# A change to a kernel

A Trainium2 kernel in Tile. Each change is traced through the code before it is run; then its result is given, and at the end why.

## The inputs

From the reference program:

~~~python
D_MODEL = 1024
BATCH = 1
SEQ = 1024
DEPTH = 2
GRID_W = 64
CTX_LEN = 256
N_MIXERS = 4
EPS = 1e-6
ROPE_THETA = 10000.0
Q_BLOCK = 128
FNET_GROUPS = 8
FNET_GROUP_DIM = D_MODEL // FNET_GROUPS
DIFF_HEAD_DIM = 64
DIFF_HEADS = D_MODEL // (2 * DIFF_HEAD_DIM)
HGRN_EXPAND = 128
HGRN_HEADS = D_MODEL // HGRN_EXPAND
HGRN_HEAD_V = D_MODEL // HGRN_HEADS
HGRN_FORGET_DIM = HGRN_HEADS * HGRN_EXPAND
HGRN_CHUNK = 64
GQA_HEAD_DIM = 128
GQA_Q_HEADS = D_MODEL // GQA_HEAD_DIM
GQA_KV_HEADS = 2
GQA_GROUP = GQA_Q_HEADS // GQA_KV_HEADS
D_FF = -(-8 * D_MODEL // (3 * 256)) * 256
N_FNET_LAYERS = len(range(0, DEPTH, N_MIXERS))
N_DIFF_LAYERS = len(range(1, DEPTH, N_MIXERS))
N_HGRN_LAYERS = len(range(2, DEPTH, N_MIXERS))
N_GQA_LAYERS = len(range(3, DEPTH, N_MIXERS))
kernel_name = 'hybrid_interleaved_dit_trunk'
_drawn_inputs = setup_inputs
def setup_inputs(seed: int = 0) -> dict:
    key = jax.random.key(seed)
    ks = iter(jax.random.split(key, 32))
    D = D_MODEL
    def nrm(shape, scale):
        return jax.random.normal(next(ks), shape, jnp.float32) * scale
    def gain(shape):
        return 1.0 + nrm(shape, 0.05)
    return {
        'x': nrm((BATCH, SEQ, D), 1.0),
        'c': nrm((BATCH, D), 1.0),
        'ctx': nrm((BATCH, CTX_LEN, D), 1.0),
        'c_ctx': nrm((D,), 1.0),
        'w_ada': nrm((DEPTH, D, 6 * D), 0.5 * D ** -0.5),
        'b_ada': nrm((DEPTH, 6 * D), 0.02),
        'norm_gain': gain((DEPTH, 2, D)),
        'ffn_w_in': nrm((DEPTH, D, 2 * D_FF), D ** -0.5),
        'ffn_w_out': nrm((DEPTH, D_FF, D), D_FF ** -0.5),
        'fnet_w_out': nrm((N_FNET_LAYERS, D, D), D ** -0.5),
        'fnet_b_out': nrm((N_FNET_LAYERS, D), 0.02),
        'diff_w_in': nrm((N_DIFF_LAYERS, D, 3 * D), D ** -0.5),
        'diff_q_gain': gain((N_DIFF_LAYERS, 2, DIFF_HEAD_DIM)),
        'diff_k_gain': gain((N_DIFF_LAYERS, 2, DIFF_HEAD_DIM)),
        'diff_lambda': nrm((N_DIFF_LAYERS, 4, DIFF_HEAD_DIM), 0.1),
        'diff_subln_gain': gain((N_DIFF_LAYERS, 2 * DIFF_HEAD_DIM)),
        'diff_w_out': nrm((N_DIFF_LAYERS, D, D), D ** -0.5),
        'hgrn_w_in': nrm((N_HGRN_LAYERS, D, 5 * D), D ** -0.5),
        'hgrn_lower_bound': nrm((2, DEPTH, HGRN_FORGET_DIM), 1.0),
        'hgrn_norm_gain': gain((N_HGRN_LAYERS, HGRN_HEAD_V)),
        'hgrn_w_out': nrm((N_HGRN_LAYERS, D, D), D ** -0.5),
        'gqa_w_in': nrm((N_GQA_LAYERS, D, (GQA_Q_HEADS + 2 * GQA_KV_HEADS) * GQA_HEAD_DIM), D ** -0.5),
        'gqa_q_gain': gain((N_GQA_LAYERS, GQA_HEAD_DIM)),
        'gqa_k_gain': gain((N_GQA_LAYERS, GQA_HEAD_DIM)),
        'gqa_w_out': nrm((N_GQA_LAYERS, D, D), D ** -0.5),
    }
def setup_inputs(seed=0):
    import zlib
    import numpy as np
    out = dict(_drawn_inputs(seed))
    spreads = {}
    factors = {'fnet_b_out': 8.0,
     'diff_q_gain': 8.0,
     'diff_k_gain': 8.0,
     'diff_lambda': 4.231,
     'diff_subln_gain': 5.649}
    for name, (base, spread) in spreads.items():
        noise = np.random.default_rng([zlib.crc32(name.encode()), seed]).standard_normal(out[name].shape)
        drawn = base * np.exp(spread * noise) if base else spread * noise
        out[name] = __import__('jax').numpy.asarray(drawn.astype(out[name].dtype))
    for name, factor in factors.items():
        out[name] = (out[name] * factor).astype(out[name].dtype)
    return out
~~~

## The kernel

This version passes the check below. Parts that the changes do not touch are left out, as marked.

~~~python
import math
from contextlib import ExitStack
import numpy as np
import concourse.bass as bass
import concourse.tile as tile
from concourse import mybir
from concourse.masks import make_identity
F32 = mybir.dt.float32
F32R = mybir.dt.float32r
BF16 = mybir.dt.bfloat16
I32 = mybir.dt.int32
AF = mybir.ActivationFunctionType
ALU = mybir.AluOpType
AX = mybir.AxisListType
PSUM = bass.MemoryType.PSUM
DRAM = bass.MemoryType.DRAM
P = 128
D = 1024
NC = D // P
L = 1024
LC = 256
T = L + LC
DFF = 2816
NF = DFF // P
H = 8
HD = 64
EPS = 1e-6
LAM_INIT = 0.8 - 0.6 * math.exp(-0.3)
TGS = [(0, 512, 0), (512, 512, 0), (1024, 256, 1)]
def trunk(tc, a, dbg=None, stop=99):
    nc = tc.nc
    V, S, G, PE = nc.vector, nc.scalar, nc.gpsimd, nc.tensor
    es = ExitStack()
    cst = es.enter_context(tc.tile_pool(name="cst", bufs=1))
    dram = es.enter_context(tc.tile_pool(name="scratch", bufs=1, space=DRAM))
    def r32(ap):
        return ap.bitcast(F32)
    def mm3(out, wh, wl, mh, ml, start, stop):
        PE.matmul(out, wh, mh, start=start, stop=False)
        PE.matmul(out, wh, ml, start=False, stop=False)
        PE.matmul(out, wl, mh, start=False, stop=stop)
    def split(hl, src, lo_eng=None):
        S.activation(out=hl[:, 0], in_=src, func=AF.Copy)
        (lo_eng or V).tensor_tensor(out=hl[:, 1], in0=src, in1=r32(hl[:, 0]), op=ALU.subtract)
    def rsqrt_ops(y, v, t, steps=3):
        yi = y.bitcast(I32)
        V.tensor_scalar(yi, v.bitcast(I32), 1, None, op0=ALU.logical_shift_right)
# ... lines 48 to 50 left out
        for _ in range(steps):
# ... lines 52 to 68 left out
    def later(n, fn):
        pend.append([n, fn])
    def tick(n=1):
        for _ in range(n):
# ... lines 73 to 80 left out
    def flush():
        while pend:
# ... lines 83 to 90 stand in the diff
    ps = main.enter_context(tc.tile_pool(name="ps", bufs=8, space=PSUM, reuse_waits="tile"))
    wp = main.enter_context(tc.tile_pool(name="wp", bufs=8))
    sp = main.enter_context(tc.tile_pool(name="sp", bufs=4))
    up = main.enter_context(tc.tile_pool(name="up", bufs=1))
    turn = [0]
    def unit(k, dtype=F32R):
        return up.tile([P, 2, 512], dtype, name=f"un{k}", bufs=1)
    def bank():
        return ps.tile([P, 512], F32, name="ps")
    def u4():
        turn[0] += 1
        return unit((2, 3, 4, 16, 17)[turn[0] % 5])
    def u4a():
        return u4() if up5 is None else up5.tile([P, 2, 512], F32R, name="u4a", bufs=8)
    up5 = None
    def u2():
# ... lines 107 to 118 stand in the diff
            nc.sync.dma_start(raw, src)
# ... lines 120 to 125 stand in the diff
    fm = ph1.enter_context(tc.tile_pool(name="fm", bufs=1, side="right"))
    mo = fm.tile([P, 2, 4, 512], F32R, name="mo")
    me = fm.tile([P, 2, 2, 512], F32R, name="me")
    mc = fm.tile([P, 2, 2, 256], F32R, name="mc")
    cs = cst.tile([P, 2, P], F32, name="cs")
    PAIRS = (0, 2, 1, 3)
    xs_ = {}
    for n, i in enumerate(PAIRS):
        for h in range(2):
            xs_[i, h] = wbig("x0")
            nc.sync.dma_start(xs_[i, h], xl[(i + 4 * h) * P:(i + 4 * h + 1) * P, :])
        G.dma_start(mo[:, :, i], a["dfto"][:, i * P:(i + 1) * P, :].rearrange("s p k -> p s k"))
# ... lines 138 to 143 stand in the diff
    nc.sync.dma_start(rows1[8:16, :], a["c_ctx"].rearrange("(k p) -> k p", p=P))
    nc.sync.dma_start(rows1[16:112, :], a["b_ada"].rearrange("l (k p) -> (l k) p", p=P))
    nc.sync.dma_start(rows2[0:32, :], a["norm_gain"].rearrange("l m (k p) -> (l m k) p", p=P))
# ... lines 147 to 153 stand in the diff
    subln = vec[:, 152:153]
    mods = [cst.tile([P, 2, 48], F32, name=f"mods{l}") for l in range(2)]
    def vectors():
        pv = bank()
        PE.transpose(out=pv[:, 0:112], in_=rows1, identity=ident[:112, :112])
        PE.transpose(out=pv[:, 112:153], in_=rows2, identity=ident[:41, :41])
# ... lines 160 to 183 stand in the diff
        accs = {c: abuf(c) if abuf else wp.tile([P, 512], F32, name=f"acc{c}", bufs=1) for c in conds}
        ws = {}
        def araw(name):
            return wp.tile([P, 512], F32, name=name, tag="araw", bufs=2)
# ... lines 188 to 191 left out
        def fin():
            for c in conds:
                pt = bank()
                for j in range(4):
                    PE.transpose(out=pt[:, j * P:(j + 1) * P], in_=accs[c][:, j * P:(j + 1) * P], identity=ident)
                dst = mods[l][:, c, blk * 4:blk * 4 + 4]
                V.tensor_reduce(out=dst, in_=pt.rearrange("p (j d) -> p j d", j=4), axis=AX.X, op=ALU.add)
                V.tensor_tensor(out=dst, in0=dst, in1=bada[l][:, blk * 4:blk * 4 + 4], op=ALU.add)
        for ch in range(ahead):
            load(ch)
        for ch in range(NC):
# ... lines 203 to 221 left out
    def ada_chain(l, blks, dve=(), done=None):
        late = []
        def finish():
            blk, fin = late.pop()
            fin()
            if done:
                done(blk)
        for blk, conds, *kw in blks:
            n = 0
            for fin in ada_steps(l, blk, conds, dve, **(kw[0] if kw else {})):
                if fin:
                    late.append((blk, fin))
                    break
                n += 1
                if late and n == 5:
                    finish()
                yield True
            else:
                if done:
                    done(blk)
        while late:
            for _ in range(3):
                yield True
            finish()
    def pump(g, n):
        for _ in range(n):
            if next(g, "end") == "end":
                return
    def mod(l, c, kind):
        return mods[l][:, c, kind * 8:kind * 8 + 8]
    def amul(l, c, which):
        t = cst.tile([P, NC], F32, name=f"amul{l}{c}{which}")
        V.scalar_tensor_tensor(out=t, in0=mod(l, c, 1 + 3 * which), scalar=1.0, in1=gain[l][which],
                               op0=ALU.add, op1=ALU.mult)
        return t
    fds = {dh: [unit(8 * dh + k) for k in range(8)] for dh in range(2)}
    xcs = []
    for i in range(2):
        x = unit(16 + i, F32).rearrange("p s d -> p (s d)")
        nc.sync.dma_start(x, xc[i * P:(i + 1) * P, :])
# ... lines 262 to 274 stand in the diff
        ss = rs[nm]
        V.tensor_scalar(ss[:, 0], ss[:, 0], 1.0 / D, EPS, op0=ALU.mult, op1=ALU.add)
        yield
        yield from rsqrt_ops(ss[:, 1], ss[:, 0], ss[:, 2])
# ... lines 279 to 282 left out
        S.activation(out=xb, in_=xb, func=AF.Copy, scale=r[:, 1:2])
# ... lines 284 to 286 left out
        V.tensor_tensor(out=f, in0=xa, in1=xb, op=ALU.subtract)
        yield
        fo[i, dh] = fds[dh][i]
        S.activation(out=fo[i, dh][:, 0], in_=f, func=AF.Copy)
        G.tensor_tensor(out=xa, in0=xa, in1=xb, op=ALU.add)
        yield
        V.tensor_tensor(out=fo[i, dh][:, 1], in0=f, in1=r32(fo[i, dh][:, 0]), op=ALU.subtract)
# ... lines 294 to 308 left out
    def odd_mm(pt, i, dc):
        u = fo[i, dc // 4]
        dsl = slice((dc % 4) * P, (dc % 4 + 1) * P)
        mm3(pt, u[:, 0, dsl], u[:, 1, dsl], mo[:, 0, i], mo[:, 1, i], i == PAIRS[0], i == PAIRS[-1])
    def even_mm(dc):
        pt = bank()
# ... lines 315 to 323 left out
    def even_evac(dc, pt):
        u = ue[dc] = uslot(dc, 1)
        p3 = pt.rearrange("p (m k) -> p m k", m=2)
        hl = [u[:, s].rearrange("p (k m) -> p m k", m=2) for s in range(2)]
        S.activation(out=hl[0], in_=p3, func=AF.Copy)
        V.tensor_tensor(out=hl[1], in0=p3, in1=r32(hl[0]), op=ALU.subtract)
    def odd_evac(dc, pt):
        uo[dc] = uslot(dc, 0)
        split(uo[dc], pt)
    ada_sc = ada_pe(0, 1)
    half = []
    def own_buf(k):
        if not half:
            for u in (2, 3, 4, 16, 17):
# ... lines 338 to 347 stand in the diff
        run(fold(i, 0))
        if n == 0:
# ... lines 350 to 356 stand in the diff
            nx = PAIRS[n + 1]
            squares([xs_[nx, h] for h in range(2)], f"x{nx}")
# ... lines 359 to 381 stand in the diff
        for i in range(2):
            dsl = slice(dq * 256, (dq + 1) * 256)
            hl = fc[i, dq] = u2()
# ... lines 385 to 388 left out
    yts = {}
# ... lines 390 to 393 left out
        pt = bank()
# ... lines 395 to 400 left out
        S.activation(out=uc[:, 0], in_=pt[:, 0:256], func=AF.Copy, scale=sc)
        V.scalar_tensor_tensor(out=uc[:, 1], in0=pt[:, 0:256], scalar=sc, in1=r32(uc[:, 0]), op0=ALU.mult, op1=ALU.subtract)
        return uc
    def group_mats(dc):
        m = fm.tile([P, 2, 2, P], F32R, name="csa", bufs=2)
        sc = A1[0][:, dc:dc + 1]
        S.activation(out=m[:, 0], in_=cs, func=AF.Copy, scale=sc)
        V.scalar_tensor_tensor(out=m[:, 1], in0=cs, scalar=sc, in1=r32(m[:, 0]), op0=ALU.mult, op1=ALU.subtract)
        return m
# ... lines 410 to 416 stand in the diff
        pr = fm.tile([P, 512], F32, name="gp", bufs=2)
        p, q = pr[:, 0:257], pr[:, 257:512]
        S.activation(out=q, in_=pq[:, 1:256], func=AF.Copy)
        S.activation(out=p, in_=pp[:, 0:257], func=AF.Copy)
        pp = bank()
# ... lines 422 to 432 stand in the diff
        group(pp[:, 0:256], csu, 0, uc, slice(0, 256))
        group(pp[:, 256:512], csu, 1, uc, slice(0, 256))
        q = s2()
        S.activation(out=q[:, 1:128], in_=pp[:, 385:512], func=AF.Copy)
        yc = ycs[:, dc % 2]
        V.tensor_copy(yc[:, 0:129:128], pp[:, 0:129:128])
        V.tensor_tensor(out=yc[:, 1:128], in0=pp[:, 1:128], in1=q[:, 1:128], op=ALU.subtract)
        V.tensor_tensor(out=yc[:, 255:128:-1], in0=pp[:, 1:128], in1=q[:, 1:128], op=ALU.add)
        G.tensor_copy(y0[:, 1, dc:dc + 1], yc[:, 0:1])
        def rest():
# ... lines 443 to 452 stand in the diff
        for j in range(n // P):
            x = wbig("xr")
            nc.sync.dma_start(x, (xc if c else xl)[(0 if c else t0) + j * P:(0 if c else t0) + (j + 1) * P, :])
            xs.append(x)
# ... lines 457 to 475 stand in the diff
            V.tensor_scalar(sh[:, :, c], mod(0, c, 0), 16.0 if c else 32.0, None, op0=ALU.mult)
        pz = bank()
        for k in range(NC):
            PE.matmul(pz[:, 2 * k:2 * k + 2], cs[:, 0], sh[:, k], start=True, stop=True)
        V.tensor_tensor(out=y0, in0=y0, in1=pz[:, 0:16].rearrange("p (k c) -> p c k", c=2), op=ALU.add)
        hl = sp.tile([P, 2, 2, NC], F32R, name="y0hl", bufs=1)
        V.tensor_copy(hl[:, 0], y0)
        V.tensor_tensor(out=hl[:, 1], in0=y0, in1=r32(hl[:, 0]), op=ALU.subtract)
        for c in range(2):
# ... lines 485 to 506 stand in the diff
    XT = xp.tile([P, NC, T], F32, name="XT")
    xt = [XT[:, :, t0:t0 + n] for t0, n, _ in TGS]
    def xturn(g, xs):
        t0, n, c = TGS[g]
        for k in range(NC):
# ... lines 512 to 518 stand in the diff
        nt = n // P
        acc = sp.tile([P, 512], F32, name="nacc", bufs=1)[:, 0:n]
        for k in range(NC):
            xk = xt[g][:, k]
# ... lines 523 to 540 left out
        def apply(dg):
            rb = bank()[:, 0:n]
            PE.matmul(rb, ones, dg.rearrange("p j q -> p (j q)"), start=True, stop=True)
            for k in range(NC):
                tt = s2()[:, 0:n]
                V.scalar_tensor_tensor(out=tt, in0=xt[g][:, k], scalar=Am[:, k:k + 1], in1=rb,
                                       op0=ALU.mult, op1=ALU.mult)
                S.activation(out=hs[k][:, 0], in_=tt, func=AF.Identity, bias=sh[:, k:k + 1])
                V.scalar_tensor_tensor(out=hs[k][:, 1], in0=tt, scalar=sh[:, k:k + 1], in1=r32(hs[k][:, 0]),
# ... lines 550 to 559 stand in the diff
                t0, n, c = TGS[g]
                pt = bank()[:, 0:n]
                for k in range(NC):
                    ksl = slice((k % 4) * P, (k % 4 + 1) * P)
                    mm3(pt, wu[k // 4][:, 0, ksl], wu[k // 4][:, 1, ksl], ins(g, k)[:, 0], ins(g, k)[:, 1], k == 0, k == NC - 1)
                xs = xt[g][:, nn]
                V.scalar_tensor_tensor(out=xs, in0=pt, scalar=gmod[c][:, nn:nn + 1], in1=xs, op0=ALU.mult, op1=ALU.add)
                if g != gs[-1]:
                    tick()
            if each:
                each(nn)
            tick()
    def hunits(g):
        return [u2() if g == 2 else unit(8 + k if g else (5, 6, 7, 18, 19, 20, 0, 1)[k]) for k in range(NC)]
    g1 = [mod(0, c, 2) for c in range(2)]
    hs = {}
    ORD = (1, 0, 2)
# ... lines 577 to 584 stand in the diff
            xturn(0, xr[0])
            xr[2] = xload(2)
# ... lines 587 to 597 stand in the diff
        blocks = [tuple(range(2 * b, 2 * b + 2)) for b in range(NF // 2 - 1)] + [(NF - 2,), (NF - 1,)]
        acts = {}
        def win(f):
            return [[wload(a["ffn_w_in"][l, h * 512:(h + 1) * 512, c0:c0 + P].rearrange("(k p) n -> p k n", p=P))
# ... lines 602 to 622 left out
        def down(fs, wo, g):
            t0, n, c = TGS[g]
            for nn in range(NC):
# ... lines 626 to 630 left out
                xs = xt[g][:, nn]
# ... lines 632 to 634 left out
        for b, fs in enumerate(blocks[:-2]):
# ... lines 636 to 646 left out
            wo = wout(fs)
# ... lines 648 to 653 left out
        wo = None
        for g in last:
            gate_up(fb, wb, (g,))
            if wo is None:
                wo = wout((fa, fb))
            down((fa, fb), wo, g)
            after(g)
    xres = dram.tile([P, NC, L], F32, name="xres")
    h1 = {}
    A3 = {}
    def mods1(blk):
        if blk == 3:
            for c in range(2):
                A3[c] = amul(1, c, 0)
    ada1_ = ada_chain(1, [(blk, (0, 1) if blk < 4 else (0,)) for blk in range(12)], done=mods1)
    def pace(g):
        def step():
# ... lines 671 to 680 stand in the diff
        t0, n, c = TGS[g]
        if c == 0:
            nc.sync.dma_start(xres[:, :, t0:t0 + n], xt[g])
        h1[g] = hunits(g)
        norm_mod(g, A3[c], mod(1, c, 0), h1[g], d1={1: 4, 2: 4, 0: 3}[g], d2=1, pool=g != 1)
    ffn(0, ORD, hs, [mod(0, c, 5) for c in range(2)], ada1, after0, (1, 2, 0))
    if dbg and "XT0b" in dbg:
        nc.sync.dma_start(dbg["XT0b"], XT)
    kD = dram.tile([2 * H, P, T], F32, name="kD")
# ... lines 690 to 696 stand in the diff
        pt = bank()
        for k in range(NC):
            hk = h1[g][k]
            PE.matmul(pt, hk[:, 0, tsl], ws[k][:, 0], start=k == 0, stop=False)
            PE.matmul(pt, hk[:, 0, tsl], ws[k][:, 1], start=False, stop=False)
            PE.matmul(pt, hk[:, 1, tsl], ws[k][:, 0], start=False, stop=k == NC - 1)
# ... lines 703 to 709 stand in the diff
    ws = qkv_w(4)
    for t in (4, 5, 6, 7, 8, 9, 0, 1, 2, 3):
        while id(h1[2 if t > 7 else t // 4]) not in ready:
            tick()
        v_tile(t, 4, ws)
    flush()
    ph2.close()
    ph3 = ExitStack()
# ... lines 718 to 746 stand in the diff
        for i, t in enumerate(ts):
            xn, t1 = q2("xn"), q2("t1")
            V.tensor_tensor(out=xn.rearrange("p (b d) -> p b d", b=8), in0=pts[i].rearrange("p (b d) -> p b d", b=8),
                            in1=y[:, 8 * i:8 * i + 8].unsqueeze(2).broadcast_to([P, 8, HD]), op=ALU.mult)
            x4, t4 = (z.rearrange("p (b d) -> p b d", b=4) for z in (xn, t1))
            if t < 8:
                V.tensor_tensor(out=t4, in0=x4, in1=tabs[:, typ, 0, t].unsqueeze(1).broadcast_to([P, 4, P]), op=ALU.mult)
                G.tensor_tensor(out=x4, in0=x4, in1=tabs[:, typ, 1, t].unsqueeze(1).broadcast_to([P, 4, P]), op=ALU.mult)
                G.tensor_tensor(out=t1.rearrange("p (b s d) -> p b s d", b=8, s=2), in0=t1.rearrange("p (b s d) -> p b s d", b=8, s=2),
                                in1=xn.rearrange("p (b s d) -> p b s d", b=8, s=2)[:, :, ::-1, :], op=ALU.add)
# ... lines 757 to 783 stand in the diff
        for c in range(2):
            nc.sync.dma_start(r32(heads[h][0][c]), kD[2 * h + c])
    def load_q(h, qg):
        qsl = slice(qg * 512, (qg + 1) * 512)
        qs = kq.tile([P, 2, 2, 512], F32R, name="q")
        for c in range(2):
            src = qD[2 * h + c, :, qsl]
            nc.sync.dma_start(r32(qs[:, c, 0]), src)
# ... lines 792 to 798 stand in the diff
            flush()
            ph3.close()
            phq = ExitStack()
            kq = phq.enter_context(tc.tile_pool(name="kq", bufs=2, side="right", reuse_waits="tile"))
            load_k(0)
            load_q(0, 0)
# ... lines 805 to 811 stand in the diff
    pss = ph4.enter_context(tc.tile_pool(name="pss", bufs=2, space=PSUM, reuse_waits="tile"))
    pst = ph4.enter_context(tc.tile_pool(name="pst", bufs=2, space=PSUM, reuse_waits="tile"))
    lp = ap.tile([P, 4, HD], F32, name="lp", bufs=1)
    nc.sync.dma_start(lp.rearrange("p a b -> p (a b)"), a["diff_lambda"].rearrange("o a b -> o (a b)").broadcast_to([P, 4 * HD]))
    lpp = ap.tile([P, 2, HD], F32, name="lpp", bufs=1)
    V.tensor_tensor(out=lpp, in0=lp[:, 0:4:2], in1=lp[:, 1:4:2], op=ALU.mult)
    ls = cst.tile([P, 4], F32, name="ls")
    V.tensor_reduce(out=ls[:, 0:2], in_=lpp, axis=AX.X, op=ALU.add)
    S.activation(out=ls[:, 2:4], in_=ls[:, 0:2], func=AF.Exp)
    nlam = cst.tile([P, 1], F32, name="nlam")
    V.tensor_tensor(out=nlam, in0=ls[:, 3:4], in1=ls[:, 2:3], op=ALU.subtract)
    V.tensor_scalar(nlam, nlam, -LAM_INIT, None, op0=ALU.add)
    sg = cst.tile([P, 1], F32, name="sg")
# ... lines 825 to 831 stand in the diff
            nc.sync.dma_start(r32(vs[:, s]), vD[s, :, h * P:(h + 1) * P].rearrange("(t p) e -> p t e", p=P))
        heads[h].append(vs)
    def qk_units(h, qg):
        if (h, qg) not in queries:
# ... lines 836 to 842 left out
        wts = [None] * 4
        es_ = {}
# ... lines 845 to 848 left out
        def unit(j, c):
            jsl = slice(j * P, (j + 1) * P)
            col = lambda i: st[:, i, j:j + 1]
            sc = pss.tile([P, 2, 512], F32, name="sc")
            for bk in range(2):
                scores(sc[:, bk], c, jsl, slice(bk * 512, (bk + 1) * 512))
            if c == 0:
                ct[j] = pst.tile([P, 2, LC], F32, name="ct", bufs=1)
                for cc in range(2):
                    scores(ct[j][:, cc], cc, jsl, slice(L, T))
            e = ap.tile([P, T], F32, name=f"e{c}", bufs=NE[c])
            V.tensor_scalar(e[:, 0:L], sc.rearrange("p a b -> p (a b)"), -1.0, 3.0e38, op0=ALU.mult, op1=ALU.min, accum_out=col(c))
            V.tensor_scalar(e[:, L:T], ct[j][:, c], -1.0, col(c), op0=ALU.mult, op1=ALU.min, accum_out=col(4 + c))
            S.activation(out=e, in_=e, func=AF.Exp, scale=-1.0, bias=col(4 + c), accum_out=col(10 + c))
            es_[c] = e
# ... lines 864 to 869 stand in the diff
                    S.activation(out=es_[1], in_=es_[1], func=AF.Copy, scale=col(12))
                G.tensor_tensor(out=es_[0], in0=es_[0], in1=es_[1], op=ALU.add)
                wts[j] = es_[0]
        return [lambda j=j, c=c: unit(j, c) for j in range(4) for c in range(2)], st, wts
    posts = {}
    def post(h, qg, po, st):
# ... lines 876 to 880 left out
        S.activation(out=of, in_=po, func=AF.Copy)
        def p1():
            pt = pst.tile([P, 512], F32, name="pt")
# ... lines 884 to 897 left out
        def norm(qs):
# ... lines 899 to 901 left out
            for q in qs:
# ... lines 903 to 905 left out
                later(5 + q if both else 2, lambda q=q, on=on: p2(q, on))
        def p2(q, on):
            pt = pst.tile([P, 512], F32, name="pt")
# ... lines 909 to 915 stand in the diff
    groups = [(h, qg) for h in range(H) for qg in range(2)]
    stream = []
    info = {}
    def need(gi):
        if gi < len(groups) and gi not in info:
            units, st, wts = qk_units(*groups[gi])
            info[gi] = (st, wts)
            stream.extend(units)
    done = 0
# ... lines 925 to 934 left out
    def oproj0():
        w = a["diff_w_out"][0]
        os_ = []
        def osp(k):
            o = ap.tile([P, 2, 512], F32R, name="os", tag="e0" if k < 7 else "e1", bufs=NE[0] if k < 7 else NE[1])
            split(o, oT[0, k])
            os_.append(o)
        for k in range(7):
# ... lines 943 to 959 stand in the diff
            for k in range(NC):
                if k == 7 and nn == 0:
                    while (0, 7) not in oT:
# ... lines 963 to 965 left out
                mm3(pt, wu[k // 4][:, 0, ksl], wu[k // 4][:, 1, ksl], os_[k][:, 0], os_[k][:, 1], k == 0, k == NC - 1)
                if k == 3:
                    yield
# ... lines 969 to 975 stand in the diff
        st, wts = info[gi]
        vs = heads[h][1]
        po = pst.tile([P, 512], F32, name="po", bufs=1)
        for kt in range(10):
            pt = pst.tile([P, 512], F32, name="pt")
# ... lines 981 to 983 left out
            split(wt, pt)
            advance(8 * (gi + 1) + LEAD + (8 * (kt + 1) + 9) // 10)
            PE.matmul(po, vs[:, 0, kt], wt[:, 0], start=kt == 0, stop=False)
# ... lines 987 to 992 stand in the diff
    while next(op0, "end") != "end":
        tick()
    flush()
    if dbg and "oT" in dbg:
        for h in range(H):
# ... lines 998 to 1027 stand in the diff
        for j in range(n // P):
            tsl = slice(j * P, (j + 1) * P)
            o = wp.tile([P, 2, 512], F32, name="o", tag="raw2", bufs=2)
            for q in range(2):
                pt = bank()
                for k in range(4):
                    PE.transpose(out=pt[:, k * P:(k + 1) * P], in_=xt[g][:, q * 4 + k, tsl], identity=ident)
                (S.copy if q else V.tensor_copy)(out=o[:, q], in_=pt)
            nc.sync.dma_start(out[t0 + j * P:t0 + (j + 1) * P, :], o.rearrange("p a b -> p (a b)"))
# ... lines 1037 to 1042 stand in the diff
    def rnd(x):
        b = np.ascontiguousarray(x, dtype=np.float32).view(np.uint32).astype(np.uint64)
# ... lines 1045 to 1048 left out
def consts():
# ... lines 1050 to 1065 left out
    rope = np.stack([np.concatenate([co, co], 1), np.concatenate([si, -si], 1)]).astype(f32)
# ... lines 1067 to 1082 left out
~~~

## The check

Each version is built for the chip and then run in the instruction-level simulator with its race detector on. The run must end, and the outputs must be finite and agree with the reference within bounds. A version can fail by a data race, a semaphore race, a deadlock, NaN or inf, wrong values, a read of memory that it has not written, or a refusal by the build. The simulator fills memory that was never written with NaN and refuses most reads of bytes that still belong to an earlier tile. Tile gives a tile its slot at its first write; tiles of one tag take their slots in the order in which the code first writes them, while other ready work may be reordered; a deadlock over slots is found when the kernel is built.

## Change 1, to the kernel above

~~~diff
--- before.py
+++ after.py
@@ -83,8 +83,6 @@
             tick()
     ident = cst.tile([P, P], F32, name="ident")
     make_identity(nc, ident)
-    identr = cst.tile([P, P], F32R, name="identr")
-    V.tensor_copy(identr, ident)
     ones = cst.tile([P, P], F32, name="ones")
     V.memset(ones, 1.0)
     main = ExitStack()
@@ -107,12 +105,17 @@
         return up.tile([P, 2, 256], F32R, name="u2", bufs=10)
     def s2():
         return sp.tile([P, 512], F32, name="s2", bufs=4)
+    late = False
     def whl():
+        if late:
+            turn[0] += 1
+            return kq.tile([P, 2, 512], F32R, name="wo", tag=f"k{turn[0] % 2}") if turn[0] % 8 < 4 else \
+                wp.tile([P, 2, 512], F32R, name="whl", bufs=4)
         return wp.tile([P, 2, 512], F32R, name="whl", bufs=8)
     def wbig(name):
         return wp.tile([P, 1024], F32, name=name, tag="whl", bufs=8)
-    def wload(src, lo_eng=None):
-        raw = wp.tile([P, 512], F32, name="raw", bufs=3)
+    def wload(src, lo_eng=None, extra=False):
+        raw = wp.tile([P, 512], F32, name="raw", tag="araw" if extra else "raw", bufs=2 if extra else 3)
         if len(src.shape) == 3:
             nc.sync.dma_start(raw.rearrange("p (a b) -> p a b", a=src.shape[1]), src)
         else:
@@ -120,6 +123,8 @@
         w = whl()
         split(w, raw, lo_eng)
         return w
+    def out_units(w, n):
+        return [wload(w[h * 512:(h + 1) * 512, n * P:(n + 1) * P].rearrange("(k p) n -> p k n", p=P)) for h in range(2)]
     xl = a["x"].rearrange("o t d -> (o t) d")
     xc = a["ctx"].rearrange("o t d -> (o t) d")
     ph1 = ExitStack()
@@ -138,6 +143,7 @@
         if n % 2:
             j = n // 2
             G.dma_start(me[:, :, j], a["dfte"][:, j * P:(j + 1) * P, :].rearrange("s p k -> p s k"))
+    nc.sync.dma_start(cs, a["dftg"].rearrange("m p k -> p m k"))
     rows1 = fm.tile([112, P], F32, name="rows1")
     rows2 = fm.tile([41, P], F32, name="rows2")
     nc.sync.dma_start(rows1[0:8, :], a["c"].rearrange("o (k p) -> (o k) p", p=P))
@@ -147,7 +153,10 @@
     nc.sync.dma_start(rows2[32:40, :], a["fnet_b_out"].rearrange("o (k p) -> (o k) p", p=P))
     nc.sync.dma_start(rows2[40:41, :], a["diff_subln_gain"])
     vec = cst.tile([P, 153], F32, name="vec")
-    cond = cst.tile([P, NC, 2], F32, name="cond")
+    cond = cst.tile([P, NC, 32], F32, name="cond")
+    V.memset(cond, 0.0)
+    quarters = cst.tile([P, 2], F32, name="quarters")
+    V.tensor_reduce(out=quarters, in_=ident.rearrange("p (j c) -> p c j", j=4)[:, 0:2], axis=AX.X, op=ALU.add)
     bada = [vec[:, 16:64], vec[:, 64:112]]
     gain = [[vec[:, 112 + 16 * l + 8 * m:120 + 16 * l + 8 * m] for m in range(2)] for l in range(2)]
     fnet_b = vec[:, 144:152]
@@ -160,24 +169,29 @@
         V.tensor_copy(vec, pv[:, 0:153])
         S.activation(out=cond[:, :, 0], in_=vec[:, 0:8], func=AF.Silu)
         S.activation(out=cond[:, :, 1], in_=vec[:, 8:16], func=AF.Silu)
-    def ada_pe(l, half):
-        pp = bank(), bank()
+    def ada_pe(l, half, buf=None):
+        ms = []
         n = 0
-        for ch in range(NC):
-            for q in range(2):
-                w = wp.tile([P, 512], F32, name="wada", tag="raw" if n % 5 < 3 else "araw", bufs=3 if n % 5 < 3 else 2)
-                n += 1
-                c0 = half * 1024 + q * 512
-                nc.sync.dma_start(w, a["w_ada"][l, ch * P:(ch + 1) * P, c0:c0 + 512])
-                PE.matmul(pp[q][0:2, :], cond[:, ch, :], w, start=ch == 0, stop=ch == NC - 1)
+        for q in range(2):
+            pp = bank()
+            c0 = half * 1024 + q * 512
+            for c4 in range(0, NC, 4):
+                ws = []
+                for ch in range(c4, c4 + 4):
+                    w = buf(n % 8) if buf else \
+                        wp.tile([P, 512], F32, name="wada", tag="raw" if n % 5 < 3 else "araw", bufs=3 if n % 5 < 3 else 2)
+                    n += 1
+                    nc.sync.dma_start(w, a["w_ada"][l, ch * P:(ch + 1) * P, c0:c0 + 512])
+                    ws.append(w)
+                for j, w in enumerate(ws):
+                    PE.matmul(pp[32 * j:32 * j + 32, :], cond[:, c4 + j, :], w, start=c4 == 0, stop=c4 == 4)
                 yield
-        ms = [s2() for _ in range(2)]
-        for q in range(2):
-            V.tensor_copy(ms[q][0:2, :], pp[q][0:2, :])
+            ms.append(s2())
+            V.tensor_copy(ms[q], pp)
         yield
         pt = bank()
         for k in range(8):
-            PE.transpose(out=pt[:, 2 * k:2 * k + 2], in_=ms[k // 4][0:2, (k % 4) * P:(k % 4 + 1) * P], identity=ident[0:2, 0:2])
+            PE.matmul(pt[:, 2 * k:2 * k + 2], ms[k // 4][:, (k % 4) * P:(k % 4 + 1) * P], quarters, start=True, stop=True)
         V.tensor_tensor(out=mods[l][:, :, half * 8:half * 8 + 8], in0=pt[:, 0:16].rearrange("p (k c) -> p c k", c=2),
                         in1=bada[l][:, half * 8:half * 8 + 8].unsqueeze(1).broadcast_to([P, 2, 8]), op=ALU.add)
     def ada_steps(l, blk, conds, dve, wbuf=None, abuf=None, ahead=1, lag=2):
@@ -262,13 +276,12 @@
         xcs.append(x)
         if i == 0:
             G.dma_start(mc, a["dftc"].rearrange("s (i p) k -> p s i k", p=P))
-            nc.sync.dma_start(cs, a["dftg"].rearrange("m p k -> p m k"))
     rs = {}
-    def squares(xs, nm):
+    def squares(xs, nm, tag="nacc"):
         n = len(xs)
         ss = cst.tile([P, 3, n], F32, name=f"ss{nm}")
         for j, x in enumerate(xs):
-            junk = sp.tile([P, 1024], BF16, name="junk", tag="nacc", bufs=1)
+            junk = sp.tile([P, 1024], BF16, name="junk", tag=tag, bufs=1 if tag == "nacc" else 4)
             S.activation(out=junk, in_=x, func=AF.Square, accum_out=ss[:, 0, j:j + 1])
         rs[nm] = ss
     def rstd_ops(nm):
@@ -338,10 +351,9 @@
                 t = unit(u, F32)
                 half.extend(t[:, s] for s in range(2))
         return half[k]
-    own = [{"wbuf": lambda ch: own_buf(4 + ch % 6), "abuf": lambda c, n=n: own_buf(2 * n + c), "ahead": 3} for n in range(2)]
-    ada0 = ada_chain(0, [(blk, (0, 1), own[n % 2]) for n, blk in enumerate((0, 1, 6, 7, 8, 9))]
-                     + [(10, (0, 1)), (11, (0, 1))], dve=(0,), done=lambda blk: ada_done(blk))
+    ada_sh = ada_pe(0, 0)
     pts = {}
+    EARLY = 7
     squares([xs_[PAIRS[0], h] for h in range(2)], f"x{PAIRS[0]}")
     run(rstd_ops(f"x{PAIRS[0]}"))
     for n, i in enumerate(PAIRS):
@@ -350,7 +362,7 @@
             pts = {dc: bank() for dc in range(4)}
         if n == 3:
             vectors()
-            pump(ada_sc, 16)
+            pump(ada_sc, 4)
         for dc in range(4):
             odd_mm(pts[dc], i, dc)
         if n < 3:
@@ -359,23 +371,30 @@
             run(rstd_ops(f"x{nx}"), fold(i, 1))
         else:
             run(fold(i, 1))
+        if n == 0:
+            pts.update({dc: bank() for dc in range(4, EARLY)})
+        for dc in range(4, EARLY):
+            odd_mm(pts[dc], i, dc)
     for dc in range(4):
         odd_evac(dc, pts[dc])
         even_evac(dc, even_mm(dc))
     A1 = []
     for dc in range(4, 8):
-        pt = bank()
-        for i in PAIRS:
-            odd_mm(pt, i, dc)
-        odd_evac(dc, pt)
+        if dc >= EARLY:
+            pts[dc] = bank()
+            for i in PAIRS:
+                odd_mm(pts[dc], i, dc)
+        odd_evac(dc, pts[dc])
         even_evac(dc, even_mm(dc))
         if dc == 4:
             pump(ada_sc, 1)
         if dc == 5:
             pump(ada_sc, 1)
             A1.extend(amul(0, c, 0) for c in range(2))
+        if dc > 5:
+            pump(ada_sh, 1)
         if dc == 6:
-            squares(xcs, "c")
+            squares(xcs, "c", "s2")
             run(rstd_ops("c"))
     fc = {}
     for dq in range(4):
@@ -410,7 +429,7 @@
     def group_dft(dc, uc, ms):
         def group(out, mat, m, u, sl):
             mm3(out, mat[:, 0, m], mat[:, 1, m], u[:, 0, sl], u[:, 1, sl], True, True)
-        y2 = unit(16 + dc % 2, F32)
+        y2 = unit((16, 17, 15)[dc % 3], F32)
         pp, pq = bank(), bank()
         group(pp[:, 0:258], ms, 0, ue[dc], slice(0, 258))
         group(pq[:, 0:256], ms, 1, ue[dc], slice(256, 512))
@@ -422,11 +441,11 @@
         group(pp[:, 0:256], ms, 0, uo[dc], slice(0, 256))
         group(pp[:, 256:512], ms, 1, uo[dc], slice(256, 512))
         o = s2()
-        V.tensor_copy(o, pp)
+        S.activation(out=o, in_=pp, func=AF.Copy)
         G.tensor_copy(y2[:, :, 0:1].rearrange("p a b -> p (a b)"), p[:, 0:257:256])
         G.tensor_tensor(out=y2[:, 1, 510:0:-2], in0=p[:, 1:256], in1=q[:, 0:255], op=ALU.add)
         G.tensor_tensor(out=y2[:, 1, 511:0:-2], in0=o[:, 0:256], in1=o[:, 256:512], op=ALU.add)
-        G.tensor_tensor(out=y2[:, 0, 2:512:2], in0=p[:, 1:256], in1=q[:, 0:255], op=ALU.subtract)
+        V.tensor_tensor(out=y2[:, 0, 2:512:2], in0=p[:, 1:256], in1=q[:, 0:255], op=ALU.subtract)
         G.tensor_tensor(out=y2[:, 0, 1:512:2], in0=o[:, 0:256], in1=o[:, 256:512], op=ALU.subtract)
         G.tensor_copy(y0[:, 0, dc:dc + 1], y2[:, 0, 0:1])
         pp = bank()
@@ -443,10 +462,11 @@
             for g in (1, 0):
                 yts[g, dc] = unit(8 + dc if g else (5, 6, 7, 18, 19, 20, 0, 1)[dc])
                 split(yts[g, dc], y2[:, g])
+        def rest_ctx():
             y = u2()
             split(y, yc)
             yts[2, dc] = y
-        return rest
+        return rest_ctx, rest
     def xload(g):
         t0, n, c = TGS[g]
         xs = []
@@ -457,19 +477,11 @@
         return xs
     gb = cst.tile([P, 2, NC], F32, name="gb")
     A2 = {}
-    waiting = []
     ada_g = ada_pe(0, 2)
+    W0 = 8
     def g1_done():
         for c in range(2):
             V.tensor_tensor(out=gb[:, c], in0=mod(0, c, 2), in1=fnet_b, op=ALU.mult)
-    def ada_done(blk):
-        if blk == 1:
-            later(2, shift)
-        if blk == 9:
-            for c in range(2):
-                A2[c] = amul(0, c, 1)
-            while waiting:
-                waiting.pop(0)()
     def shift():
         sh = sp.tile([P, NC, 2], F32, name="sh", bufs=1)
         for c in range(2):
@@ -485,22 +497,30 @@
             for k in range(NC):
                 G.tensor_copy(yts[2 * c, k][:, :, 0:1], hl[:, :, c, k:k + 1])
     ycs = sp.tile([P, 2, 256], F32, name="ycs", tag="nacc", bufs=1)
-    prev = rest = None
+    prev = None
+    rests = []
     xr = {}
     for dc in range(NC + 1):
         cur = (ctx_dft(dc), group_mats(dc)) if dc < NC else None
         if dc:
-            nxt = group_dft(dc - 1, *prev)
-            if rest:
-                rest()
-            rest = nxt
-            pump(ada_g, 3 if dc < 7 else 1)
+            rests.append(group_dft(dc - 1, *prev))
+            for n, r in ((2, 0), (3, 1)):
+                if dc >= n:
+                    rests[dc - n][r]()
+            if dc < 5:
+                pump(ada_sh, 1)
+            if 1 < dc < 7 or dc == 8:
+                pump(ada_g, 1)
             if dc == 8:
                 g1_done()
         if dc == 6:
             xr[1] = xload(1)
+        if dc == W0:
+            first = out_units(a["fnet_w_out"][0], 0)
         prev = cur
-    rest()
+    rests[7][0]()
+    rests[6][1]()
+    rests[7][1]()
     ph1.close()
     ph2 = ExitStack()
     xp = ph2.enter_context(tc.tile_pool(name="xp", bufs=1, side="right", reuse_waits="tile"))
@@ -512,7 +532,10 @@
             pt = bank()
             for j, x in enumerate(xs):
                 PE.transpose(out=pt[:, j * P:(j + 1) * P], in_=x[:, k * P:(k + 1) * P], identity=ident)
-            S.activation(out=xt[g][:, k], in_=pt[:, 0:n], func=AF.Identity, bias=gb[:, c, k:k + 1])
+            if k % 2:
+                V.tensor_scalar(xt[g][:, k], pt[:, 0:n], gb[:, c, k:k + 1], None, op0=ALU.add)
+            else:
+                S.activation(out=xt[g][:, k], in_=pt[:, 0:n], func=AF.Identity, bias=gb[:, c, k:k + 1])
     ready = set()
     def norm_mod(g, Am, sh, hs, d1=3, d2=1, pool=False):
         t0, n, c = TGS[g]
@@ -550,10 +573,8 @@
                                        op0=ALU.add, op1=ALU.subtract)
             ready.add(id(hs))
         later(d1, rstd)
-    def out_units(w, n):
-        return [wload(w[h * 512:(h + 1) * 512, n * P:(n + 1) * P].rearrange("(k p) n -> p k n", p=P)) for h in range(2)]
-    def proj_resid(gs, w, ins, gmod, each=None):
-        nxt = out_units(w, 0)
+    def proj_resid(gs, w, ins, gmod, each=None, first=None):
+        nxt = first or out_units(w, 0)
         for nn in range(NC):
             wu, nxt = nxt, out_units(w, nn + 1) if nn + 1 < NC else None
             for g in gs:
@@ -577,8 +598,21 @@
     def fnet_norm(g):
         hs[g] = hunits(g)
         norm_mod(g, A2[TGS[g][2]], mod(0, TGS[g][2], 3), hs[g], d1=2, pool=True)
+    def ada2_():
+        yield from ada_pe(0, 3, own_buf)
+        yield from ada_pe(0, 4, own_buf)
+        for c in range(2):
+            A2[c] = amul(0, c, 1)
+        fnet_norm(1)
+        yield from ada_pe(0, 5, own_buf)
+    AP = 1
+    ada2 = ada2_()
+    def each2(nn):
+        pump(ada2, 1)
     def each1(nn):
-        pump(ada0, 4)
+        if nn == 0:
+            shift()
+        pump(ada2, AP)
         if nn == 1:
             xr[0] = xload(0)
         if nn == 5:
@@ -587,11 +621,8 @@
         if nn == 7:
             xturn(2, xr[2])
     xturn(1, xr[1])
-    proj_resid((1,), a["fnet_w_out"][0], lambda g, k: yts[g, k], g1, each1)
-    waiting.append(lambda: fnet_norm(1))
-    proj_resid((0, 2), a["fnet_w_out"][0], lambda g, k: yts[g, k], g1, lambda nn: pump(ada0, 4 if nn < 6 else 1))
-    while not A2:
-        next(ada0)
+    proj_resid((1,), a["fnet_w_out"][0], lambda g, k: yts[g, k], g1, each1, first)
+    proj_resid((0, 2), a["fnet_w_out"][0], lambda g, k: yts[g, k], g1, each2)
     fnet_norm(0)
     later(4, lambda: fnet_norm(2))
     def ffn(l, tgs, hs, gmod, per_block, after, last):
@@ -671,10 +702,10 @@
             if next(g, "end") != "end":
                 later(1, step)
         step()
-    pace(ada0)
+    pace(ada2)
     def ada1(b):
         if b == 0:
-            for _ in ada0:
+            for _ in ada2:
                 pass
             pace(ada1_)
     def after0(g):
@@ -690,7 +721,7 @@
     qD = dram.tile([2 * H, P, L], F32, name="qD")
     vD = dram.tile([2, T, D], F32, name="vD")
     def qkv_w(cb):
-        return [wload(a["diff_w_in"][0, k * P:(k + 1) * P, cb * 512:(cb + 1) * 512]) for k in range(NC)]
+        return [wload(a["diff_w_in"][0, k * P:(k + 1) * P, cb * 512:(cb + 1) * 512], extra=k in (3, 4)) for k in range(NC)]
     def qkv_mm(t, ws):
         g, tl = (t // 4, t % 4)
         tsl = slice(tl * P, (tl + 1) * P)
@@ -703,7 +734,7 @@
         return pt
     def v_tile(t, cb, ws):
         pt = qkv_mm(t, ws)
-        vv = u4()
+        vv = unit((18, 19, 18)[t - 7]) if cb == 5 and t > 6 else u4()
         split(vv, pt)
         nc.sync.dma_start(vD[:, t * P:(t + 1) * P, (cb - 4) * 512:(cb - 3) * 512].rearrange("s p e -> p s e"), r32(vv))
         tick()
@@ -718,29 +749,44 @@
     qp = ph3.enter_context(tc.tile_pool(name="qp", bufs=1, side="right", reuse_waits="tile"))
     tabs = qp.tile([P, 2, 2, 8, P], F32, name="tabs")
     gns = qp.tile([P, 2, P], F32, name="gns")
-    rope = qp.tile([P, 2, 8, HD], F32, name="rope")
-    nc.sync.dma_start(rope, a["rope"].rearrange("s (t p) d -> p s t d", p=P))
+    identr = qp.tile([P, P], F32R, name="identr")
+    V.tensor_copy(identr, ident)
+    rope = [s2().rearrange("p (t d) -> p t d", t=8) for _ in range(2)]
+    for i in range(2):
+        nc.sync.dma_start(rope[i], a["rope"][i].rearrange("(t p) d -> p t d", p=P))
     for j, nm in enumerate(("diff_q_gain", "diff_k_gain")):
         nc.sync.dma_start(gns[:, j, :], a[nm].rearrange("o c d -> o (c d)").broadcast_to([P, P]))
     V.tensor_scalar(gns[:, 0, :], gns[:, 0, :], HD ** -0.5, None, op0=ALU.mult)
     for j in range(2):
         for s in range(2):
             for cc in range(2):
-                V.tensor_tensor(out=tabs[:, j, s, :, cc * HD:(cc + 1) * HD], in0=rope[:, s],
+                V.tensor_tensor(out=tabs[:, j, s, :, cc * HD:(cc + 1) * HD], in0=rope[s],
                                 in1=gns[:, j, cc * HD:(cc + 1) * HD].unsqueeze(1).broadcast_to([P, 8, HD]), op=ALU.mult)
     def q2(nm, bufs=2):
         return qp.tile([P, 512], F32, name=nm, bufs=bufs)
-    def qk_tiles(ts, cb, typ, ws):
+    def qk_tiles(ts, cb, typ, ws, ahead=None):
         n = len(ts)
         sm = sp.tile([P, 3, 16], F32, name="smq", bufs=2)
         pts = []
         for i, t in enumerate(ts):
             pt = qkv_mm(t, ws)
+            nxt = qkv_w(ahead) if ahead is not None and t == ts[-1] else None
             sq = q2("sq")
             S.activation(out=sq, in_=pt, func=AF.Square)
             V.tensor_reduce(out=sm[:, 0, 8 * i:8 * i + 8], in_=sq.rearrange("p (b d) -> p b d", b=8), axis=AX.X, op=ALU.add)
             pts.append(pt)
             tick()
+        def fin(t, hl):
+            tr = u4()
+            for q in range(2):
+                pb = bank().bitcast(F32R)
+                for j in range(4):
+                    PE.transpose(out=pb[:, j * P:(j + 1) * P], in_=hl[:, q * 4 + j].rearrange("p s d -> p (s d)"), identity=identr)
+                S.activation(out=tr[:, q], in_=r32(pb), func=AF.Copy)
+            dst = (qD if typ == 0 else kD)
+            c8 = (cb % 2) * 8
+            nc.sync.dma_start(dst[c8:c8 + 8, :, t * P:(t + 1) * P].rearrange("b p t -> p b t"),
+                              r32(tr).rearrange("p s (b t) -> p (s b) t", b=4))
         v, y, tm = (sm[:, q, 0:8 * n] for q in range(3))
         V.tensor_scalar(v, v, 1.0 / HD, EPS, op0=ALU.mult, op1=ALU.add)
         rsqrt(y, v, tm)
@@ -757,27 +803,19 @@
             else:
                 V.tensor_tensor(out=t4, in0=x4, in1=gns[:, 1].unsqueeze(1).broadcast_to([P, 4, P]), op=ALU.mult)
             def halves(t=t, t1=t1):
-                hl = u4().rearrange("p s d -> p (s d)").rearrange("p (b s d) -> p b s d", b=8, s=2)
+                hl = qp.tile([P, 8, 2, HD], F32R, name="hl", bufs=2)
                 xb = t1.rearrange("p (b d) -> p b d", b=8)
                 S.activation(out=hl[:, :, 0], in_=xb, func=AF.Copy)
                 V.tensor_tensor(out=hl[:, :, 1], in0=xb, in1=r32(hl[:, :, 0]), op=ALU.subtract)
                 later(1, lambda: fin(t, hl))
-            later(1 + i, halves)
-        def fin(t, hl):
-            tr = u4()
-            for q in range(2):
-                pb = bank().bitcast(F32R)
-                for j in range(4):
-                    PE.transpose(out=pb[:, j * P:(j + 1) * P], in_=hl[:, q * 4 + j].rearrange("p s d -> p (s d)"), identity=identr)
-                S.activation(out=tr[:, q], in_=r32(pb), func=AF.Copy)
-            dst = (qD if typ == 0 else kD)
-            c8 = (cb % 2) * 8
-            nc.sync.dma_start(dst[c8:c8 + 8, :, t * P:(t + 1) * P].rearrange("b p t -> p b t"),
-                              r32(tr).rearrange("p s (b t) -> p (s b) t", b=4))
-    for cb in (2, 3, 0, 1):
-        ws = qkv_w(cb)
-        for t in range(0, 8 if cb < 2 else 10, 2):
-            qk_tiles((t, t + 1), cb, cb // 2, ws)
+            later(2 + i, halves)
+        return nxt
+    ws = qkv_w(2)
+    for cb, nx in ((2, 3), (3, 0), (0, 1), (1, 5)):
+        tiles = range(0, 8 if cb < 2 else 10, 2)
+        for t in tiles:
+            nxt = qk_tiles((t, t + 1), cb, cb // 2, ws, nx if t == tiles[-1] else None)
+        ws = nxt
     heads, queries = {}, {}
     def load_k(h):
         heads[h] = [[kq.tile([P, T], F32R, name=f"k{c}") for c in range(2)]]
@@ -792,7 +830,6 @@
             nc.sync.dma_start(r32(qs[0:HD, c, 1]), src[HD:P])
             nc.sync.dma_start(r32(qs[HD:P, c, 1]), src[0:HD])
         queries[h, qg] = qs
-    ws = qkv_w(5)
     for t in range(10):
         v_tile(t, 5, ws)
         if t == 2:
@@ -805,7 +842,9 @@
     flush()
     main.close()
     up3 = ExitStack()
-    op = up3.enter_context(tc.tile_pool(name="op", bufs=8, reuse_waits="tile"))
+    op = up3.enter_context(tc.tile_pool(name="op", bufs=1, reuse_waits="tile"))
+    def ot(k, dtype):
+        return op.tile([P, 2, 512], dtype, name=f"ot{k}")
     xt0 = up3.enter_context(tc.tile_pool(name="xt0", bufs=1, reuse_waits="tile")).tile([P, NC, 512], F32, name="xt0")
     ph4 = ExitStack()
     ap = ph4.enter_context(tc.tile_pool(name="ap", bufs=2, reuse_waits="tile"))
@@ -825,7 +864,7 @@
     V.tensor_scalar(sg, subln, 1.0 - LAM_INIT, None, op0=ALU.mult)
     oT = {}
     pairs = {}
-    NE, LEAD, POOLM = (11, 3), 5, (1, 3)
+    NE, LEAD, POOLM, RAMP = (11, 3), 5, (1, 2, 3), (1, 3)
     def load_v(h):
         vs = ap.tile([P, 2, 10, P], F32R, name="v")
         for s in range(2):
@@ -864,6 +903,10 @@
             if c == 1:
                 V.reciprocal(col(12), col(11))
                 V.scalar_tensor_tensor(out=col(12), in0=col(12), scalar=nlam, in1=col(10), op0=ALU.mult, op1=ALU.mult)
+                if (h, qg) == (0, 0) and j in RAMP:
+                    V.scalar_tensor_tensor(out=es_[0], in0=es_[1], scalar=col(12), in1=es_[0], op0=ALU.mult, op1=ALU.add)
+                    wts[j] = es_[0]
+                    return
                 if j in POOLM:
                     G.tensor_tensor(out=es_[1], in0=es_[1], in1=col(12).broadcast_to([P, T]), op=ALU.mult)
                 else:
@@ -909,7 +952,7 @@
             for j in range(4):
                 PE.transpose(out=pt[:, j * P:(j + 1) * P], in_=on[:, j * P:(j + 1) * P], identity=ident)
             if h % 2 == 0:
-                pairs[q] = op.tile([P, 2, 512], F32, name="oT")
+                pairs[q] = ot(h + q, F32)
             oT[q, h] = pairs[q][:, h % 2]
             S.activation(out=oT[q, h], in_=pt, func=AF.Copy, scale=sg)
         later(2 if both else 1, p1)
@@ -943,17 +986,28 @@
             osp(k)
             if k % 2:
                 yield
-        raws = [kq.tile([P, 4, 512], F32, name="raws", tag="q") for _ in range(2)]
-        for nn in range(NC):
+        raws = ap.tile([P, 5, 512], F32, name="raws", tag="v")
+        def weights(nn):
             wu = []
-            for h in range(2):
-                i = (2 * nn + h) % 8
-                raw = raws[i // 4][:, i % 4]
+            ring = [raws[:, (2 * nn + h) % 5] for h in range(2)]
+            nn %= NC
+            for h, raw in enumerate(ring):
                 nc.sync.dma_start(raw.rearrange("p (a b) -> p a b", a=4),
                                   w[h * 512:(h + 1) * 512, nn * P:(nn + 1) * P].rearrange("(k p) n -> p k n", p=P))
-                u = kq.tile([P, 2, 512], F32R, name="wo", tag=f"k{nn % 2}")
+                u = kq.tile([P, 2, 512], F32R, name="wo", tag=f"k{h}")
                 split(u, raw)
                 wu.append(u)
+            return wu
+        for nn in range(NC):
+            wu = weights(nn)
+            if nn == 3:
+                for k in range(5):
+                    os1(k)
+            if nn == 5:
+                for k in (5, 6):
+                    os1(k)
+                for i in range(2):
+                    nc.sync.dma_start(xt1[i], xres[:, 4 * i:4 * i + 4, 512:1024])
             if nn % 2 == 0:
                 acc = pss.tile([P, 2, 512], F32, name="acc", tag="sc")
             pt = acc[:, nn % 2]
@@ -969,7 +1023,16 @@
             xs = xt0[:, nn]
             V.scalar_tensor_tensor(out=xs, in0=pt, scalar=mod(1, 0, 2)[:, nn:nn + 1], in1=xs, op0=ALU.mult, op1=ALU.add)
             yield
-    nc.sync.dma_start(xt0, xres[:, :, 0:512])
+        first.append(weights(NC))
+    first = []
+    xt1 = []
+    osb = []
+    def os1(k):
+        if not k:
+            xt1.extend(kq.tile([P, 4, 512], F32, name="xt1", tag="q") for _ in range(2))
+        o = ot((0, 2, 4, 1, 3, 6, 5)[k], F32R)
+        split(o, oT[1, k])
+        osb.append(o)
     op0 = oproj0()
     advance(8 + LEAD)
     for gi, (h, qg) in enumerate(groups):
@@ -987,6 +1050,8 @@
             PE.matmul(po, vs[:, 1, kt], wt[:, 0], start=False, stop=False)
             PE.matmul(po, vs[:, 0, kt], wt[:, 1], start=False, stop=kt == 9)
             tick()
+            if gi == 2 and kt < NC:
+                nc.sync.dma_start(xt0[:, kt], xres[:, kt, 0:512])
             if gi == len(groups) - 1:
                 pump(op0, 1)
         post(h, qg, po, st)
@@ -998,30 +1063,28 @@
             for qg in range(2):
                 nc.sync.dma_start(dbg["oT"][h, qg], oT[qg, h])
     ph4.close()
-    phq.close()
     ph5 = ExitStack()
     ps = ph5.enter_context(tc.tile_pool(name="ps5", bufs=8, space=PSUM, reuse_waits="tile"))
     wp = ph5.enter_context(tc.tile_pool(name="wp5", bufs=8, reuse_waits="tile"))
     sp = ph5.enter_context(tc.tile_pool(name="sp5", bufs=6, reuse_waits="tile"))
     up5 = ph5.enter_context(tc.tile_pool(name="up5", bufs=8, reuse_waits="tile"))
-    def osplit(g):
-        os_ = []
-        for k in range(NC):
-            o = up5.tile([P, 2, 512], F32R, name="u4a", bufs=8)
-            split(o, oT[g, k])
-            os_.append(o)
-        return os_
-    xp = ph5.enter_context(tc.tile_pool(name="xp5", bufs=1, side="right", reuse_waits="tile"))
-    xt = [xt0, xp.tile([P, NC, 512], F32, name="xt1")]
+    class Halves:
+        def __init__(self, tiles):
+            self.tiles = tiles
+        def __getitem__(self, i):
+            return self.tiles[i[1] // 4][(i[0], i[1] % 4) + i[2:]]
+    late = True
+    turn[0] = 0
+    xt = [xt0, Halves(xt1)]
     A4 = amul(1, 0, 1)
-    nc.sync.dma_start(xt[1], xres[:, :, 512:1024])
     hs = {g: [] for g in range(2)}
     hs[0] = [up5.tile([P, 2, 512], F32R, name="h5") for _ in range(NC)]
-    os_ = osplit(1)
+    os_ = osb + [u4a()]
+    split(os_[7], oT[1, 7])
     proj_resid((1,), a["diff_w_out"][0], lambda g, k: os_[k], [mod(1, 0, 2)],
-               lambda nn: nn == 0 and norm_mod(0, A4, mod(1, 0, 3), hs[0]))
-    hs[1] = [op.tile([P, 2, 512], F32R, name="h5", tag="oT") for _ in range(NC)]
-    norm_mod(1, A4, mod(1, 0, 3), hs[1])
+               lambda nn: nn == 0 and norm_mod(0, A4, mod(1, 0, 3), hs[0], d2=2), first[0])
+    hs[1] = [ot(k, F32R) for k in range(NC)]
+    norm_mod(1, A4, mod(1, 0, 3), hs[1], d1=2)
     out = a["out"].rearrange("o t d -> (o t) d")
     def store(g):
         t0, n, c = TGS[g]
@@ -1037,6 +1100,7 @@
     ffn(1, (0, 1), hs, [mod(1, 0, 5)], lambda b: None, store, (0, 1))
     flush()
     ph5.close()
+    phq.close()
     up3.close()
     es.close()
 def _split(m):
~~~

### Trace

1. Hunks in order.
   - `identr` moves from `cst` to `qp`.
   - `whl` gets a `late` branch over `kq` tags k0/k1 and `wp` bufs=4; `wload` gets `extra` (tag araw); `out_units` moves up.
   - The `cs` DMA moves earlier. `cond` becomes [P,8,32], zeroed. `quarters` is new.
   - `ada_pe` writes four 32-row column tiles of one bank and folds them with `quarters`.
   - `squares` may use tag s2. `ada_sh` is new and `EARLY = 7` opens three more banks.
   - `y2` rotates over units 16, 17, 15; rests run two and three trips late.
   - `ada2` replaces `ada0`; `shift` runs at nn 0; `first` weights are prefetched.
   - QKV: prefetch by `ahead`, `hl` in `qp`, `rope` in s2, later delay `2 + i`, `vv` in units 18/19.
   - Attention: `ot(k)`, `RAMP`, `raws` under tag v, `os1`, `xt1` in tag q, `Halves`, `phq` closed after `ph5`.

2. `ada_pe` numerics. Does every row of `pp` get written? `pp[32*j:32*j+32, :]`, j = 0..3, covers 128 rows, with 32 stationary columns each. `V.memset(cond, 0.0)` fills columns 2..31 before `vectors()` writes columns 0 and 1. Chunk c4=0 starts and c4=4 accumulates. The Trainium skill (PSUM) says `first_mm` clears per bank and 32-partition quadrant, so the four starts do not clear one another. Output starts 0/32/64/96 are legal column tiles.

3. `quarters[p,c]` sums `ident[p, 32j+c]` over j, so it is 1 where p mod 32 = c. `matmul(pt, ms, quarters)` gives the sum of the four quarters for c = 0, 1, which equals the old transpose of two rows. Shapes [128,128] by [128,2] agree.

4. Generator counts. `ada_pe` yields 2×2 times, then once after the second `ms`, and the sixth resume finishes. `ada_sc`: 4 + 1 + 1, so mods kind 1 exist before `amul(0, c, 0)` at dc 5. `ada_sh`: dc 6, 7, then dc 1..4, six, done before `shift`. `ada_g`: dc 2..6 and 8, six, then `g1_done`. All close.

5. `ada2_` has 15 yields; `each1` gives 8 pumps and `each2` 8, so resume 16 ends it at nn 7. Resume 11, at nn 2 of the second projection, runs `A2` and `fnet_norm(1)`, after g=1 is projected. Could `own_buf` units 2,3,4,16,17 still be held when `ffn` wants them through `u4`? The generator is exhausted before `ffn`, so all their accessors precede it. `buf(n % 8)` rewrites a region eight loads later, a tracked write after read.

6. Weight slots in `ada_pe` without `buf`: n = 0..3 takes three raw and one araw; 4..7 one araw and three raw; 8..11 two and two. Never more than 3 and 2 live within one group of four.

7. Banks with EARLY = 7. Seven `pts` are open and one bank is left. `pv` takes it and is copied out; `pp` of q=0 follows, copied into `ms[0]` during pump 3; `pp` of q=1 then holds it until pump 5 at dc 4. `even_mm(0)` needs a bank, and `odd_evac(0, ...)` stands before it and frees one. No cycle.

8. s2 slots: `ms[0]` and `ms[1]` of `ada_g` are held from dc 4 and dc 6 to dc 8, leaving two of four for `uc`, `o` and `q`, whose readers depend on no later s2. This closes too.

9. Rests. Trip dc calls `group_dft(dc-1)`, then `rests[dc-2][0]` and `rests[dc-3][1]`; after the loop 7 ctx, 6, 7. `ycs[:, d%2]` is rewritten by group d+2 on trip d+3, after ctx rest d on trip d+2. `y2` of d is reused by d+3 on trip d+4, after rest d on trip d+3. Unit 15 serves d = 2 and 5 and then `yts[1,7]`, written last. Was unit 15 free at d = 2? `fds[1][7]` as a fold is read no later than `even_mm(7)`. Whether `uslot` also places something there is in left-out lines, and nothing printed shows it.

10. `shift` at nn 0 of the g=1 projection: it writes `yts[2 * c, k]`, groups 0 and 2 only, which are read by the later `proj_resid((0, 2), ...)`. `first` at dc 8 takes 2 whl slots beside 4 of `xload(1)`, within 8.

11. QKV delay. `t1` has bufs=2, and the second tile's `halves` may now be emitted after the next pair's writes of `t1`. Does the second new `t1` wait on a read that comes later in code? Yes, possibly, but that read needs only the old `t1` and an `hl` slot, not the new `t1`, so it is ready work that may go ahead. `hl` itself: each `fin` follows its `halves` by one tick, so about two are live against bufs=2, and `fin` depends on neither new `t1`. No cycle.

12. `nxt = qkv_w(ahead)` is emitted after the last `qkv_mm` of the old `ws`, so the eight slots have their last readers before them. The chain 2→3→0→1→5 hands `v_tile` its weights. `identr` lives until `ph3.close()`, behind `flush()`. `vv` in un18/un19 for t = 7, 8, 9: `h1[0]` held them, last read at t = 3.

13. `os1` targets. k=0,1,2 go to ot0, ot2, ot4 (q=0 halves, consumed by `osp`); k=3→ot1 (heads 0,1 of q=1, read at k=0,1); k=4→ot3 (read at 2,3); k=5→ot6 (oT[0,7] split at nn 0, while this is nn 5); k=6→ot5 (read at 4,5). ot7 keeps oT[1,6] and oT[1,7] until `split(os_[7], oT[1, 7])`. No slot is wanted before its reader is emitted.

14. `xt1`: two 8 KiB tiles in tag q, the same bytes as `qs`; `Halves` maps `[:, k]` to tile k//4, index k%4, also with a third index in `store`. `raws` is 10240 bytes, equal to the v tile. `weights(NC)` reduces nn to 0 after the ring is chosen, so it loads block 0, used as `first[0]`.

15. `whl` late: turns 1,2,3 → k1,k0,k1; 4..7 → wp; 8..11 → k0,k1,k0,k1. Any eight in a row hold four wp, two k0, two k1, so tile n reuses the slot of n−8. `first[0]` takes one extra slot of each k tag until nn 0 is multiplied, before the third late tile needs it. The `ffn` weight order is partly left out.

16. `RAMP` computes es0 + es1·col(12), the same sum, on VectorE with SBUF fp32. `POOLM` adds j=2 on GpSimd, SBUF only. Space: `qp` gains 8 KiB + 0.5 KiB and loses 4 KiB; the totals cannot be formed from the printed lines.

17. Every place traced closes on printed lines. The riskiest new access is the reuse of oT tiles by `os1`, closed by the order of its table (0,2,4,1,3,6,5). The residue is space and slot order in left-out lines. The forecast is a pass.

Verdict before the run: it passes the check (chance of passing: 77 in 100).

### Result

The version passed the check.

## Why change 1 passed

A near version read memory that it had not written, or went out of bounds:

~~~text
RuntimeError: Attempt to read data for sbuf tensor mods0_122 (id: 25) accessed memory that's uninitialized
~~~

From that version to this one:

~~~diff
--- before.py
+++ after.py
@@ -354,5 +354,5 @@
     ada_sh = ada_pe(0, 0)
     pts = {}
-    EARLY = 6
+    EARLY = 7
     squares([xs_[PAIRS[0], h] for h in range(2)], f"x{PAIRS[0]}")
     run(rstd_ops(f"x{PAIRS[0]}"))
@@ -508,5 +508,5 @@
                 if dc >= n:
                     rests[dc - n][r]()
-            if dc < 4:
+            if dc < 5:
                 pump(ada_sh, 1)
             if 1 < dc < 7 or dc == 8:
@@ -605,4 +605,5 @@
             A2[c] = amul(0, c, 1)
         fnet_norm(1)
+        yield from ada_pe(0, 5, own_buf)
     AP = 1
     ada2 = ada2_()
@@ -702,9 +703,8 @@
                 later(1, step)
         step()
-    ada0 = ada_chain(0, [(10, (0, 1)), (11, (0, 1))], dve=(0,))
-    pace(ada0)
+    pace(ada2)
     def ada1(b):
         if b == 0:
-            for _ in ada0:
+            for _ in ada2:
                 pass
             pace(ada1_)
~~~

The place easiest to break is the number of times `ada_sh = ada_pe(0, 0)` is resumed. The generator yields five times: once for each of the four `c4` groups over two `q`, and once after the last copy into `ms`. Its write of `mods[l][:, :, half * 8:half * 8 + 8]`, here columns 0 to 7 of layer 0, comes only on the sixth resume.

The passing version gives exactly six. `if dc > 5: pump(ada_sh, 1)` gives two, at dc 6 and 7, and `if dc < 5: pump(ada_sh, 1)`, under `if dc:`, gives four, at dc 1 to 4. `shift`, called at `nn == 0`, then reads `mod(0, c, 0)` after the write.

In the near version the line was `if dc < 4:`, so dc 1 to 3 gave three resumes, five in all. The generator stopped at its last yield and the write was never issued. The message names `mods0_122` as uninitialized. It names no pair; the likely reader is the `V.tensor_scalar(sh[:, :, c], mod(0, c, 0), ...)` in `shift`.

The rule comes from the code and the message: code after a generator's last yield runs only on one more resume, and here the simulator refused a read of bytes never written.

On a chip. No chip run of this version is shown, and a pass in the simulator leaves that open.

The trace in hindsight. The forecast was right. Step 4 decided it: it counts six resumes of `ada_sh` (dc 6, 7, then dc 1 to 4) and puts the end before `shift`. That is the count the near version missed by one. 

Step 9 on unit 15 rested on the left-out `uslot` lines, step 11 on left-out parts of `tick`, step 15 on the partly left-out `ffn` weight order, and step 16 on a space total that cannot be formed. The pass settles those four for the build and the simulator only. Step 17 named the `os1` reuse as the riskiest access; the near run points instead to the resume count of step 4. No second fault was named.

To carry over. Where a change drives a Python generator by counted `pump` calls, count its yields and require one resume more than that before the first reader of what it writes after its last yield.
